# Two-layer gated trunk with memory attention, spatial mixing and three-branch attention

A Trainium2 kernel in raw Bass, and a series of changes to it. Each change is traced through the code, then its result is given.

SP streams 112 weight chunks per layer into the four-slot ring `raw`; ACT copies each chunk into `w_hi`, the DVE forms the remainder in `w_lo`, and the PE multiplies with three products per pair in `three`. Each layer walks 56 blocks of two chunks, with most results alternating between the PSUM banks `pj[0]` and `pj[1]`, and `halves` interleaves the chunks of `OUT0` and `OUT1`. From block `CZ0` on, sixteen attention units run as a pipeline beside the projections: `score`, `maxima`, `exps`, `weigh`, `turn`, `copy_turned` and `values`. The `BR` blocks are combined through `mix_products`, and the `OUT` blocks are added to `xs`. Every engine runs its own program, and all order between engines comes from counting semaphores such as `lo_done`, `chunk_used`, `expd` and `mix_prod`.

## The inputs

The reference program's inputs, by name, type and shape:

~~~text
x: float32 [1, 256, 1024]
mem: float32 [1, 256, 1024]
positions: int32 [1, 256]
norm_gain: float32 [2, 1024]
w_in: float32 [2, 1024, 9240]
ln_v_gain: float32 [2, 512]
ln_v_bias: float32 [2, 512]
w_spatial: float32 [2, 4, 128, 128]
b_spatial: float32 [2, 4, 128]
cmp_pe_k: float32 [2, 32, 128]
cmp_w1_k: float32 [2, 32, 128, 128]
cmp_w2_k: float32 [2, 128, 128]
cmp_pe_v: float32 [2, 32, 128]
cmp_w1_v: float32 [2, 32, 128, 128]
cmp_w2_v: float32 [2, 128, 128]
mem_norm_gain: float32 [1024]
w_mem_kv: float32 [2, 1024, 1024]
w_branch_a: float32 [2, 512, 1024]
w_branch_b: float32 [2, 1024, 1024]
w_branch_c: float32 [2, 512, 1024]
w_out: float32 [2, 1024, 1024]
final_norm_gain: float32 [1024]
~~~

## The kernel

This version passes the check below. Parts that the changes do not touch are left out, as marked.

~~~python
from contextlib import ExitStack
import numpy as np
import concourse.bass as bass
from concourse import mybir
F32 = mybir.dt.float32
F32R = mybir.dt.float32r
I32 = mybir.dt.int32
ACT = mybir.ActivationFunctionType
ALU = mybir.AluOpType
AX = mybir.AxisListType
P = 128
D = 1024
S = 256
M = 256
DEPTH = 2
KT = D // P
HD = 128
HEADS = 8
GROUPS = 2
REP = HEADS // GROUPS
MH = 4
AW = 512
AG = 4
CB, CS = 32, 16
NCMP = 16
HALF = 16
ROT = 32
EPS = 1e-6
NEG = -1e30
SCALE = float(HD) ** -0.5
THETA = 500000.0
TWO_PI_HI = 6.28125
TWO_PI_MID = 0.0019350051879882812
TWO_PI_LO = 3.0199159819585e-07
INV_TWO_PI = 0.15915494309189535
ROUND = 12582912.0
PI_IN = 3.1415925
CW = 1024
RAW = 4
SPL = 4
LEAD = 3
BLOCKS = (["MK0", "MK1", "MV0", "MV1", "KC", "VC", "KS", "KW", "VS", "VW", "AV0", "AV1", "AU0", "AU1", "AZ0", "AZ1",
           "WK0", "WK1", "WV0", "WV1", "Q0", "Q1", "Q2", "Q3", "CQ0", "CQ1", "CZ0", "CZ1", "BZ0", "BZ1", "BZ2", "BZ3"]
          + [f"MG{i}" for i in range(12)] + [f"BR{i}" for i in range(8)] + [f"OUT{i}" for i in range(4)])
AT = {name: i for i, name in enumerate(BLOCKS)}
NB = len(BLOCKS)
NC = 2 * NB
KIND = ["".join(c for c in name if c.isalpha()) for name in BLOCKS]
TOKEN_MAJOR = ("MV", "VS", "VW", "AV", "OUT")
COPIED = ("MK", "MV", "KC", "VC", "KS", "KW", "VS", "VW", "AV", "AU", "Q", "CQ")
ROPED = ("KC", "KS", "KW", "Q")
GATED = ("AZ", "CZ", "BZ")
UNITS = ([("mem", h) for h in range(MH)]
         + [u for g in range(GROUPS) for u in ([("late", REP * g + i) for i in range(REP)]
                                              + [("early", REP * g), ("early", REP * g + 2)])])
NU = len(UNITS)
FIRST_SLOT = AT["CZ0"]
PV_OF = {}
# ... lines 59 to 61 left out
NPV = len(PV_OF)
def halves(b):
    if b in (AT["OUT0"], AT["OUT1"]):
        return [(AT["OUT0"], b - AT["OUT0"]), (AT["OUT1"], b - AT["OUT0"])]
    return [(b, 0), (b, 1)]
def count_before(kinds, b):
    return sum(k in kinds for k in KIND[:b])
BLK_HI = {AT["VS"]: 0, AT["AU0"]: 1}
CMP_DIAG = {AT["WV0"]: 0, AT["Q0"]: 1}
CMP_TANH = {AT["WV0"]: 0, AT["Q0"]: 1}
CMP_OUT = {AT["WV1"]: 0, AT["Q1"]: 1}
OA_HI = {AT["WV0"]: 0, AT["WV1"]: 1}
N_COPY, N_ROPE, N_GATED = (count_before(k, NB) for k in (COPIED, ROPED, GATED))
PAR = {}
# ... lines 76 to 79 left out
NPAR = _at
def trunk(nc, x, mem, positions, stream, par, rows, mem_gain, final_gain, rot_consts, out):
    ctx = ExitStack()
    with ctx:
        def sb(name, shape, dt=F32):
            return ctx.enter_context(nc.sbuf_tensor(name, shape, dt))
        def sem(name):
            return ctx.enter_context(nc.semaphore(name))
        def bank(name, width=512):
            return ctx.enter_context(nc.psum_tensor(name, [P, width], F32))
        memory_hi = nc.dram_tensor("memory_hi", [P, KT * M], F32, kind="Internal").ap()
        memory_lo = nc.dram_tensor("memory_lo", [P, KT * M], F32, kind="Internal").ap()
# ... lines 92 to 186 left out
        def after(eng, s, n):
            if n > 0:
                eng.wait_ge(s, n)
        def wait_block(eng, l, b):
            eng.wait_ge(chunk_used, l * NC + (2 * b + 3 if b == AT["OUT0"] else 2 * b + 2))
        def n_copied(l, name):
            return l * N_COPY + count_before(COPIED, AT[name]) + 1
        def n_roped(l, name):
            return l * N_ROPE + count_before(ROPED, AT[name]) + 1
        def n_gated(l, name):
            return l * N_GATED + count_before(GATED, AT[name]) + 1
        def wait_evacuated(eng, l, b):
# ... lines 199 to 212 left out
            elif k == "BR":
                eng.wait_ge(mix_prod, 8 * l + p - AT["BR0"] + 1)
            else:
                eng.wait_ge(x_added, 4 * l + p - AT["OUT0"] + 1)
        def key_view(part, branch):
            return keys[0:part, :, NCMP:].rearrange("p g (t b n) -> p g t b n", t=2, b=2)[:, :, :, branch, :]
        def oa_view(t):
            return ua[:, :, P * t:P * t + P]
        def probs_mem():
            return probs[:, :, :].rearrange("p a b -> p (a b)")[:, 0:512].rearrange("p (t n) -> p t n", t=2)
        def out_place(part, u):
            kind, h = UNITS[u]
            if kind == "mem":
                return part[:, 12 + h, :]
            g = h // REP
            t = 1 if kind == "late" else 0
            return part[:, 4 + REP * g:4 + REP * (g + 1), P * t:P * t + P]
        def out_source(u):
            return ot[:, 0:256] if UNITS[u][0] == "mem" else ot[:, :].rearrange("p (h n) -> p h n", h=REP)
# ... lines 232 to 239 left out
        def bank_view(b):
            v = pj[b % 2]
            if KIND[b] in ("KS", "KW"):
                return v[:, :].rearrange("p (g t n) -> p g t n", g=2, t=2)
            return v[:, :].rearrange("p (a n) -> p a n", a=2)
# ... lines 245 to 257 left out
        def _(sp):
            def chunk(c):
                if c >= RAW:
                    sp.wait_ge(lo_done, c - RAW + 1)
                sp.dma_start(raw[:, c % RAW, :], stream[c]).then_inc(raw_in[c % RAW], 16)
            sp.dma_start(mems[:, 0, :], mem[0:P, :]).then_inc(mem_in[0], 16)
            for l in range(DEPTH):
                if l:
                    wait_block(sp, l - 1, AT["BR7"])
                    if l == 1:
                        sp.wait_ge(memory_out, 32)
                    sp.dma_start(o_hi[:, 0:KT, :].rearrange("p k m -> p (k m)").bitcast(F32), memory_hi).then_inc(memory_in, 16)
                    sp.dma_start(o_lo[:, 0:KT, :].rearrange("p k m -> p (k m)").bitcast(F32), memory_lo).then_inc(memory_in, 16)
                for i in range(NC):
                    if l == 0 and i == 2:
                        sp.dma_start(xs[:, :, :], x.rearrange("(t p) d -> p t d", p=P)).then_inc(x_in, 16)
                    if i == 3:
                        after(sp, cmp_ready, 2 * l)
                        after(sp, oa_sum, 2 * l)
                        after(sp, h_lo_done, KT * (l + 1) if l else 0)
                        sp.dma_start(pars[:, :], par[l]).then_inc(pars_in, 16)
                        sp.dma_start(lnb[:, :, :], rows[l:l + 1].to_broadcast([P, 3, AW])).then_inc(pars_in, 16)
                    chunk(l * NC + i)
                    if l == 0 and i == 3:
                        sp.wait_ge(h_lo_done, KT)
                        sp.wait_ge(h_hi_done, KT)
                        sp.dma_start(memory_hi, o_hi[:, 0:KT, :].rearrange("p k m -> p (k m)").bitcast(F32)).then_inc(memory_out, 16)
                        sp.dma_start(memory_lo, o_lo[:, 0:KT, :].rearrange("p k m -> p (k m)").bitcast(F32)).then_inc(memory_out, 16)
            sp.wait_ge(oa_sum, 2 * DEPTH)
            sp.dma_start(lnb[:, 0:2, :].rearrange("p a n -> p (a n)"),
                         final_gain.to_broadcast([P, D])).then_inc(pars_in, 16)
            for t in range(2):
                sp.wait_ge(fin, t + 1)
                sp.dma_start(out[t * P:(t + 1) * P, :], xn[:, t, :]).then_inc(out_done, 16)
            sp.wait_ge(memory_out, 32)
            sp.wait_ge(out_done, 32)
        @block.tensor
        def _(pe):
            def three(dst, a_hi, a_lo, b_hi, b_lo, first, last):
                pe.matmul(dst, a_hi, b_hi, start=first, stop=False, skip_group_check=True)
                pe.matmul(dst, a_lo, b_hi, start=False, stop=False, skip_group_check=True)
                return pe.matmul(dst, a_hi, b_lo, start=False, stop=last, skip_group_check=True)
# ... lines 300 to 311 left out
            def work(l, step, part):
                c = l * NC + 2 * step + part
                b, half = halves(step)[part]
                s = c % SPL
                k = KIND[b]
                pe.wait_ge(lo_done, c + 1)
                if half == 0 and k not in ("WK", "WV"):
                    wait_evacuated(pe, l, b)
                p = pj[b % 2]
                whi, wlo = w_hi[:, s, :], w_lo[:, s, :]
                if k in ("WK", "WV"):
                    acc = sc[:, 0:512] if k == "WK" else sc[:, 512:1024]
                    o0 = 0 if k == "WK" else 4
                    bh = o_hi[:, o0:o0 + 4, :].rearrange("p a b -> p (a b)")
                    bl = o_lo[:, o0:o0 + 4, :].rearrange("p a b -> p (a b)")
                    part = 2 * (b - AT[k + "0"]) + half
                    for i in range(2):
                        l4 = 2 * part + i
                        mm = three(acc, bh[:, P * l4:P * l4 + P], bl[:, P * l4:P * l4 + P],
                                   whi[:, 512 * i:512 * i + 512], wlo[:, 512 * i:512 * i + 512],
                                   l4 == 0, l4 == 7)
                elif k in TOKEN_MAJOR:
                    ah, al = (o_hi, o_lo) if k == "MV" else (h_hi, h_lo)
                    for t in range(2):
                        for j in range(4):
                            kt = 4 * half + j
                            mm = three(p[:, 256 * t:256 * t + 256], ah[:, kt, P * t:P * t + P],
                                       al[:, kt, P * t:P * t + P], whi[:, 256 * j:256 * j + 256],
                                       wlo[:, 256 * j:256 * j + 256],
                                       half == 0 and t == 0 and j == 0, half == 1 and j == 3)
                else:
                    for j in range(KT):
                        if k == "BR":
                            kt = KT * half + j
                            ah, al = o_hi, o_lo
                            if kt < 4:
                                dst, first, last = p[:, 0:256], kt == 0, kt == 3
# ... lines 349 to 352 left out
                        else:
                            kt = j
                            ah, al = (o_hi, o_lo) if k == "MK" else (h_hi, h_lo)
                            dst, first, last = p[:, 256 * half:256 * half + 256], j == 0, j == KT - 1
                            if half == 0 and (b == AT["KC"] or (l == 0 and b == 0)):
                                pe.wait_ge(h_lo_done, KT * (l + 1 if b else 0) + kt + 1)
                        wh, wl = whi[:, P * j:P * j + P], wlo[:, P * j:P * j + P]
                        mm = three(dst, wh, wl, ah[:, kt, :], al[:, kt, :], first, last)
                mm.then_inc(chunk_used, 1)
            def branch_gates(l):
                pe.wait_ge(wg_split_lo, l + 1)
                for j in range(KT):
                    mm = three(tr[0:24, 0:S], wg_hi[:, 24 * j:24 * j + 24], wg_lo[:, 24 * j:24 * j + 24],
                               h_hi[:, j, :], h_lo[:, j, :], j == 0, j == KT - 1)
                mm.then_inc(g_mm, 1)
            def turn_gates(l):
                pe.wait_ge(g_half, l + 1)
                for t in range(2):
                    mm = pe.transpose(tc[:, 24 * t:24 * t + 24], gt[:, P * t:P * t + P], ident[0:24, 0:24])
                mm.then_inc(g_tr, 1)
# ... lines 373 to 380 left out
            def compress_sum(l, i):
                pe.wait_ge(diag_ready, 2 * l + i + 1)
                if l == 0 and i == 0:
                    pe.wait_ge(consts, 9)
                pe.wait_ge(g_ready, l + 1)
                after(pe, cmp_act, 2 * l + i)
                pe.matmul(tr[:, 0:32], diag[:, :], fold[:, :], start=True, stop=True).then_inc(cmp_sum, 1)
            def compress_out(l, i):
                pe.wait_ge(cmp_act, 2 * l + i + 1)
                if i == 0:
                    pe.matmul(tc[:, 0:32], pars[:, PAR["w2_k"]], hs[:, :], start=True, stop=True).then_inc(cmp_mm, 1)
                else:
                    pe.wait_ge(cmp_ready, 2 * l + 1)
                    for g in range(GROUPS):
                        mm = pe.matmul(tc[0:NCMP, HD * g:HD * g + HD], hs[:, NCMP * g:NCMP * g + NCMP],
                                       pars[:, PAR["w2_v"]], start=True, stop=True)
                    mm.then_inc(cmp_mm, 1)
            def score(l, u):
                kind, h = UNITS[u]
                if u == 0:
                    pe.wait_ge(diag_ready, 2 * l + 2)
                    pe.wait_ge(copied, n_copied(l, "CQ1"))
                after(pe, expd, l * NU + u)
                if l == 0 and u == 0:
                    pe.wait_ge(consts, 9)
                if kind == "mem":
                    for t in range(2):
                        mm = pe.matmul(sc[:, 256 * t:256 * t + 256], cq[:, h, P * t:P * t + P], mk[:, h, :],
                                       start=True, stop=True)
                    mm.then_inc(scores, 1)
                    return
                g = h // REP
                if u == MH:
                    pe.wait_ge(roped, n_roped(l, "Q3"))
                    pe.wait_ge(cmp_ready, 2 * l + 2)
                if kind == "late":
                    qq = q[:, h, P:2 * P]
                    pe.matmul(sc[:, 0:272], qq, keys[:, g, 0:272], start=True, stop=False)
                    pe.matmul(sc[:, 0:272], identr[:, :], neg[:, 1, :], start=False, stop=True)
                    pe.matmul(sc[:, 528:784], qq, keys[:, g, 272:528], start=True, stop=False)
                    pe.matmul(sc[:, 528:784], identr[:, :], neg[:, 0, NCMP:], start=False, stop=True).then_inc(scores, 1)
                else:
                    for j in range(2):
                        pe.matmul(sc[:, 512 * j:512 * j + 272], q[:, h + j, 0:P], keys[:, g, 0:272],
                                  start=True, stop=False)
                        mm = pe.matmul(sc[:, 512 * j:512 * j + 272], identr[:, :], neg[:, 0, :],
                                       start=False, stop=True)
                    mm.then_inc(scores, 1)
            def turn(l, u):
                kind, h = UNITS[u]
                pe.wait_ge(weighted, l * NU + u + 1)
                after(pe, pt_ready, l * NU + u)
                if kind == "mem":
# ... lines 434 to 449 left out
            def values(l, u):
                kind, h = UNITS[u]
                i = PV_OF[u]
                pe.wait_ge(pt_ready, l * NU + u + 1)
                after(pe, o_prod, l * NPV + i)
                if i == 0:
                    pe.wait_ge(oa_sum, 2 * l + 2)
                if kind == "mem":
                    for kt in range(2):
                        mm = pe.matmul(pv[:, 0:256], mv[:, kt, P * h:P * h + P], pt[:, kt, 0:256],
                                       start=kt == 0, stop=kt == 1)
                    mm.then_inc(pv_done, 1)
                    return
                g = h // REP
                tiles = (0, 1) if kind == "late" else (0,)
                first = True
                for kt in tiles:
                    for br in range(2):
                        pe.matmul(pv[:, :], vals[:, kt, br, HD * g:HD * g + HD], pt[:, 2 * br + kt, :],
                                  start=first, stop=False)
                        first = False
                pe.matmul(pv[:, :], vcmp[:, HD * g:HD * g + HD], ptc[:, :], start=False, stop=True).then_inc(pv_done, 1)
            for l in range(DEPTH):
# ... lines 473 to 476 left out
                for b in range(NB):
# ... lines 478 to 481 left out
                    if b == AT["WV0"]:
                        pe.wait_ge(blk_lo, 2 * l + 2)
                    if b == AT["BR0"]:
                        pe.wait_ge(oa_lo, 2 * (l + 1))
                        pe.wait_ge(oa_hi, 2 * (l + 1))
                    s = b - FIRST_SLOT
                    if KIND[b] == "BR":
                        if b - AT["BR0"] >= 2:
                            pe.wait_ge(mix_prod, 8 * l + b - AT["BR0"] - 1)
                        else:
                            pe.wait_ge(expd, NU * (l + 1))
                    if b == AT["OUT0"]:
                        pe.wait_ge(mix_lo, 8 * l + 4)
                    if b == AT["OUT1"]:
                        pe.wait_ge(mix_lo, 8 * (l + 1))
                    work(l, b, 0)
                    if b == AT["WK0"]:
                        spatial(l)
                    if b == AT["WV0"]:
                        compress_sum(l, 0)
                    if b == AT["WV1"]:
                        compress_out(l, 0)
                    if b == AT["Q0"]:
                        compress_sum(l, 1)
                    if b == AT["Q1"]:
                        compress_out(l, 1)
                    if s >= 2 and s - 2 in PV_OF:
                        values(l, s - 2)
                    if 0 <= s < NU:
                        score(l, s)
                    if b == AT["BR0"]:
                        pe.wait_ge(ob_lo, NPV * (l + 1))
                        pe.wait_ge(ob_hi, NPV * (l + 1))
                    work(l, b, 1)
                    if b == AT["AV0"]:
                        branch_gates(l)
                    if b == AT["AU0"]:
                        turn_gates(l)
                    if 1 <= s <= NU:
                        turn(l, s - 1)
        @block.scalar
        def _(act):
            def split(c):
                if c >= DEPTH * NC:
                    return
                act.wait_ge(raw_in[c % RAW], 16 * (c // RAW + 1))
                if c >= SPL:
                    act.wait_ge(chunk_used, c - SPL + 1)
                act.activation(w_hi[:, c % SPL, :], raw[:, c % RAW, :], ACT.Copy).then_inc(hi_done, 1)
            def square(n, src):
                if n == 1:
                    act.wait_ge(x_in, 16)
                    act.wait_ge(xn_ready, 2)
                for t in range(2):
                    if n == 0:
                        act.wait_ge(mem_in[t], 16)
                    act.activation(xn[:, t, :], src[:, t, :], ACT.Square,
                                   accum_out=sq[:, t, 0:1]).then_inc(squares, 1)
            def square_part(l, i):
                act.wait_ge(x_added, 4 * l + i + 1)
                a = 256 * i
                for t in range(2):
                    ins = act.activation(xn[:, t, a:a + 256], xs[:, t, a:a + 256], ACT.Square,
                                         accum_out=sq[:, t, i:i + 1])
                ins.then_inc(squares, 1)
            def norm_hi(n, hi, gain):
                banks = [sc[:, 0:512], sc[:, 512:1024], tr, tc]
                if n >= 2:
                    wait_block(act, n - 2, AT["OUT3"])
                for k in range(KT):
                    act.wait_ge(h_tr, 4 * n + k // 2 + 1)
                    act.activation(hi[:, k, :], banks[k // 2][:, 256 * (k % 2):256 * (k % 2) + 256], ACT.Copy,
                                   scale=gain[:, k:k + 1]).then_inc(h_hi_done, 1)
# ... lines 555 to 573 left out
            def exps(l, u):
                kind, h = UNITS[u]
                act.wait_ge(maxed, 2 * (l * NU + u + 1))
                after(act, turned, l * NU + u)
                if kind == "mem":
# ... lines 579 to 582 left out
                elif kind == "late":
                    act.activation(probs[:, 0, 0:NCMP], sc[:, 0:NCMP], ACT.Exp, bias=negmax[:, 0, 0:1],
                                   accum_out=sums[:, 0, 0:1])
                    for br in range(2):
                        a = NCMP + P * br
                        ins = act.activation(probs[:, :, a:a + P], sc2[:, :, a:a + P], ACT.Exp,
                                             bias=negmax[:, 0, br + 1:br + 2], accum_out=sums[:, 0, br + 1:br + 2])
                else:
                    for j in range(2):
                        for i, (a, e) in enumerate(((0, NCMP), (NCMP, NCMP + P), (NCMP + P, NCMP + 2 * P))):
                            ins = act.activation(probs[:, j, a:e], sc[:, 512 * j + a:512 * j + e], ACT.Exp,
                                                 bias=negmax[:, j, i:i + 1], accum_out=sums[:, j, i:i + 1])
                ins.then_inc(expd, 1)
            def copy_turned(l, u):
                kind, h = UNITS[u]
                act.wait_ge(turned, l * NU + u + 1)
                n_before = sum(1 for v in PV_OF if v < u)
                after(act, pv_done, l * NPV + n_before)
# ... lines 601 to 612 left out
                act.activation(dst, trv, ACT.Copy)
                act.activation(ptc[:, P * hh:P * (hh + n)], tc[0:NCMP, P * hh:P * (hh + n)],
                               ACT.Copy).then_inc(pt_ready, 1)
            def out_hi(l, u):
                i = PV_OF[u]
                act.wait_ge(o_prod, l * NPV + i + 1)
                act.activation(out_place(o_hi, u), out_source(u), ACT.Copy).then_inc(ob_hi, 1)
            def mix_high(l, i):
                act.wait_ge(mix_add, 2 * (8 * l + i + 1))
                act.activation(h_hi[:, i, :], mix[:, 0, :], ACT.Copy).then_inc(mix_hi, 1)
            act.dma_start(mems[:, 1, :], mem[P:2 * P, :]).then_inc(mem_in[1], 16)
            act.dma_start(mgain[:, :], mem_gain).then_inc(consts_in, 16)
            act.dma_start(rc[:, :], rot_consts).then_inc(consts_in, 16)
            act.dma_start(pos, positions.to_broadcast([ROT, S])).then_inc(consts_in, 16)
            act.wait_ge(consts, 1)
            square(0, mems)
            split(0)
            for c in range(1, LEAD):
                split(c)
            act.wait_ge(consts_in, 48)
            norm_hi(0, o_hi, mgain)
            square(1, xs)
            act.wait_ge(angle, 10)
            act.activation(rot[:, 0:S], sinb[:, :], ACT.Sin)
            act.activation(rot[:, S:2 * S], cosb[:, :], ACT.Sin).then_inc(trig, 1)
            for l in range(DEPTH):
                for b in range(NB):
                    c = l * NC + 2 * b
                    s = b - FIRST_SLOT
                    split(c + LEAD)
                    if 2 <= s < NU + 2:
                        copy_turned(l, s - 2)
                    if b > 0:
                        first_half(l, b - 1)
# ... lines 647 to 659 left out
                    if b in BLK_HI:
                        i = BLK_HI[b]
                        act.wait_ge(blk_ready, 6 * l + 3 * i + 3)
                        if l == 0 and i == 0:
                            act.wait_ge(memory_out, 32)
                        act.activation(o_hi[:, 4 * i:4 * i + 4, :].rearrange("p a b -> p (a b)"),
                                       blk.rearrange("p l g n -> p (l g n)"), ACT.Copy).then_inc(blk_hi, 1)
                    if b in CMP_DIAG:
# ... lines 668 to 686 left out
                    if b in OA_HI:
                        t = OA_HI[b]
                        act.wait_ge(oa_prod, 2 * l + t + 1)
                        act.activation(o_hi[:, 0:4, P * t:P * t + P], oa_view(t), ACT.Copy).then_inc(oa_hi, 1)
                    if 0 <= s < NU:
                        exps(l, s)
                    if s - 2 in PV_OF:
                        out_hi(l, s - 2)
                    if 1 <= b - AT["BR0"] <= 8:
                        mix_high(l, b - AT["BR0"] - 1)
                    if b == AT["OUT2"]:
                        square_part(l, 0)
# ... lines 699 to 703 left out
        def _(dve):
            swap = [(i + HALF) % ROT for i in range(ROT)]
            def split(c):
                if c >= DEPTH * NC:
                    return
                dve.wait_ge(hi_done, c + 1)
                if c >= SPL:
                    dve.wait_ge(chunk_used, c - SPL + 1)
                dve.tensor_tensor(w_lo[:, c % SPL, :], raw[:, c % RAW, :], w_hi[:, c % SPL, :].bitcast(F32),
                                  ALU.subtract).then_inc(lo_done, 1)
            def normalise(n, src, dst):
                for t in range(2):
                    dve.wait_ge(rstd_ready, 2 * n + t + 1)
                    dve.tensor_scalar(dst[:, t, :], src[:, t, :], rstd[:, t:t + 1], None, ALU.mult)\
                       .then_inc(xn_ready, 1)
            def row_sums(n):
                for t in range(2):
                    dve.wait_ge(squares, 2 * n + t + 1 if n < 2 else 4 * n)
                    after(dve, rstd_ready, 2 * n)
                    dve.tensor_reduce(ss[:, t:t + 1], sq[:, t, :], AX.X, ALU.add).then_inc(summed, 1)
            def norm_lo(n, hi, lo, gain):
                banks = [sc[:, 0:512], sc[:, 512:1024], tr, tc]
                for k in range(KT):
                    dve.wait_ge(h_hi_done, KT * n + k - k % 2 + 2)
                    dve.scalar_tensor_tensor(lo[:, k, :], banks[k // 2][:, 256 * (k % 2):256 * (k % 2) + 256],
                                             gain[:, k:k + 1], hi[:, k, :].bitcast(F32), ALU.mult,
                                             ALU.subtract).then_inc(h_lo_done, 1)
            def shuffle(l, b):
                i = l * N_ROPE + count_before(ROPED, b)
                dve.wait_ge(copied, n_copied(l, BLOCKS[b]))
                after(dve, roped, i)
                t, r, _, _ = rope_view(b)
                dve.stream_shuffle(r, t, swap).then_inc(shuffled, 1)
# ... lines 737 to 760 left out
            def layernorm_scale(l):
                dve.wait_ge(v_stats, 4 * l + 4)
                dve.wait_ge(lstd_step, 2 * l + 2)
                for t in range(2):
                    dve.tensor_scalar(vn[:, t, :], vn[:, t, :], mvar[:, t, 0:1], lstd[:, t:t + 1], ALU.subtract,
                                      ALU.mult).then_inc(vn_scaled, 1)
            def mix_products(l, i):
                b = AT["BR0"] + i
                wait_block(dve, l, b)
                dve.wait_ge(tanh_m, 12 * (l + 1))
                after(dve, mix_lo, 8 * l + i)
                after(dve, mix_hi, 8 * l + i)
                for br in range(2):
                    dve.scalar_tensor_tensor(mix[:, br, :], gates[:, KT * br + i, :], 1.0,
                                             pj[b % 2][:, 256 * br:256 * br + 256], ALU.add, ALU.mult)
                a = 512 * (b % 2)
                dve.scalar_tensor_tensor(mix[:, 2, :], gates[:, 2 * KT + i, :], 1.0, sc[:, a:a + 256],
                                         ALU.add, ALU.mult).then_inc(mix_prod, 1)
            def add_out(l, i):
                b = AT["OUT0"] + i
                wait_block(dve, l, b)
                xv = xs[:, :, 256 * i:256 * i + 256]
                dve.tensor_tensor(xv, pj[b % 2][:, :].rearrange("p (t n) -> p t n", t=2), xv, ALU.add)\
                   .then_inc(x_added, 1)
            def maxima(l, u):
                kind, h = UNITS[u]
                dve.wait_ge(scores, l * NU + u + 1)
                after(dve, expd, l * NU + u)
                if kind == "mem":
# ... lines 790 to 803 left out
            def weigh(l, u):
                kind, h = UNITS[u]
                n = 2 * (l * NU + u)
                dve.wait_ge(expd, l * NU + u + 1)
                if kind == "mem":
                    dve.reciprocal(weight[:, 0, 0:2], sums[:, 0, 0:2]).then_inc(wstep, 2)
                    dve.wait_ge(wstep, n + 2)
                    pm = probs_mem()
                    for t in range(2):
                        ins = dve.tensor_scalar(pm[:, t, :], pm[:, t, :], weight[:, 0, t:t + 1], None, ALU.mult)
                    ins.then_inc(weighted, 1)
                    return
                late = kind == "late"
                m = 1 if late else 2
                tile = 1 if late else 0
                dve.reciprocal(weight[:, 0:m, :], sums[:, 0:m, :]).then_inc(wstep, 1)
                dve.wait_ge(wstep, n + 1)
                dve.tensor_tensor(weight[:, 0:m, :], weight[:, 0:m, :],
                                  bgate[:, tile, 3 * h:3 * h + 3 * m].rearrange("p (m n) -> p m n", m=m),
                                  ALU.mult).then_inc(wstep, 1)
                dve.wait_ge(wstep, n + 2)
                for j in range(m):
                    dve.scalar_tensor_tensor(probs[:, j, 0:NCMP], probs[:, j, 0:NCMP], weight[:, j, 0:1],
                                             keep[:, tile, :], ALU.mult, ALU.mult)
                    for br in range(2):
                        a = NCMP + P * br
                        v = probs[:, :, a:a + P] if late else probs[:, j, a:a + P]
                        ins = dve.tensor_scalar(v, v, weight[:, j, br + 1:br + 2], None, ALU.mult)
                ins.then_inc(weighted, 1)
# ... lines 833 to 840 left out
                    dve.scalar_tensor_tensor(ot[:, 0:256], pv[:, 0:256], 0.25, zc[:, h, :], ALU.mult, ALU.mult)\
                       .then_inc(o_prod, 1)
                    return
                dve.wait_ge(gated, n_gated(l, "BZ3"))
                g = h // REP
                t = 1 if kind == "late" else 0
                dve.scalar_tensor_tensor(ot[:, :].rearrange("p (h n) -> p h n", h=REP),
                                         pv[:, :].rearrange("p (h n) -> p h n", h=REP), 0.25,
                                         zb[:, REP * g:REP * g + REP, P * t:P * t + P], ALU.mult, ALU.mult)\
                   .then_inc(o_prod, 1)
            row_sums(0)
            normalise(0, mems, mems)
            for c in range(LEAD):
                split(c)
            norm_lo(0, o_hi, o_lo, mgain)
            row_sums(1)
            ang, turns = rot[:, 0:S], rot[:, S:2 * S]
            dve.wait_ge(consts_in, 48)
            dve.tensor_copy(cosb[:, :], pos).then_inc(angle, 1)
            dve.wait_ge(angle, 1)
            dve.tensor_scalar(ang, cosb[:, :], rc[:, 0:1], None, ALU.mult).then_inc(angle, 1)
            dve.wait_ge(angle, 2)
            dve.tensor_scalar(turns, ang, INV_TWO_PI, ROUND, ALU.mult, ALU.add).then_inc(angle, 1)
            dve.wait_ge(angle, 3)
            dve.tensor_scalar(turns, turns, ROUND, None, ALU.subtract).then_inc(angle, 1)
            for i, part in enumerate((TWO_PI_HI, TWO_PI_MID, TWO_PI_LO)):
                dve.wait_ge(angle, 4 + i)
                dve.scalar_tensor_tensor(ang, turns, -part, ang, ALU.mult, ALU.add).then_inc(angle, 1)
            dve.wait_ge(angle, 7)
            dve.tensor_scalar(sinb[:, :], ang, PI_IN, -PI_IN, ALU.min, ALU.max).then_inc(angle, 1)
            dve.wait_ge(angle, 8)
            dve.scalar_tensor_tensor(cosb[:, :], sinb[:, :], -1.0, sinb[:, :], ALU.mult, ALU.max).then_inc(angle, 1)
            dve.wait_ge(angle, 9)
            dve.tensor_scalar(cosb[:, :], cosb[:, :], -1.0, float(np.pi / 2), ALU.mult, ALU.add).then_inc(angle, 1)
            dve.wait_ge(trig, 1)
            dve.tensor_copy(cosb[:, :], rot[:, S:2 * S]).then_inc(tables, 1)
            dve.tensor_scalar(sinb[:, :], rot[:, 0:S], rc[:, 1:2], None, ALU.mult).then_inc(tables, 1)
            for l in range(DEPTH):
                for b in range(NB):
                    c = l * NC + 2 * b
                    s = b - FIRST_SLOT
                    split(c + LEAD)
                    if b == AT["MK0"] and l:
                        row_sums(1 + l)
                    if b == AT["MK1"]:
                        normalise(1 + l, xs, xn)
                    if b == AT["MV1"]:
                        norm_lo(1 + l, h_hi, h_lo, pars[:, PAR["gain"]])
                    if 1 <= s <= NU:
                        weigh(l, s - 1)
                    if 1 <= b - AT["BR0"] <= 8:
                        mix_products(l, b - AT["BR0"] - 1)
                    if 2 <= b - AT["OUT0"]:
                        add_out(l, b - AT["OUT0"] - 1)
                    split(c + LEAD + 1)
                    if 0 <= s < NU:
                        maxima(l, s)
                    if b > 0 and KIND[b - 1] in ROPED:
                        shuffle(l, b - 1)
                    if b > 0 and KIND[b - 1] in GATED:
                        gate(l, b - 1)
                    if s - 2 in PV_OF:
                        out_product(l, s - 2)
# ... lines 904 to 937 left out
        def _(pool):
# ... lines 939 to 973 left out
            def split_blocks(l, i):
                pool.wait_ge(blk_hi, 2 * l + i + 1)
                pool.tensor_tensor(o_lo[:, 4 * i:4 * i + 4, :].rearrange("p a b -> p (a b)"),
                                   blk.rearrange("p l g n -> p (l g n)"),
                                   o_hi[:, 4 * i:4 * i + 4, :].rearrange("p a b -> p (a b)").bitcast(F32),
                                   ALU.subtract).then_inc(blk_lo, 1)
            pool.memset(ident[:, :], 0.0).then_inc(const_step, 1)
            pool.memset(fold[:, :], 0.0).then_inc(const_step, 1)
            pool.memset(keep[:, :, :], 1.0).then_inc(const_step, 1)
            pool.memset(ot[:, :], 0.0).then_inc(const_step, 1)
            pool.memset(minus_half[:, :], -0.5).then_inc(const_step, 1)
            pool.memset(sq[:, :, :], 0.0).then_inc(consts, 1)
            pool.wait_ge(const_step, 5)
            pool.affine_select(out=ident[:, :], in_=ident[:, :], compare_op=ALU.not_equal, fill=1.0, base=0,
                               pattern=[[-1, P]], channel_multiplier=1).then_inc(consts, 1)
            inverse_root(0)
            for j in range(4):
                pool.affine_select(out=fold[:, :], in_=fold[:, :], compare_op=ALU.not_equal, fill=1.0,
                                   base=-32 * j, pattern=[[-1, 32]], channel_multiplier=1).then_inc(const_step, 1)
                pool.wait_ge(const_step, 6 + j)
            mv0 = ot[:, 0:2 * NCMP].rearrange("p (t n) -> p t n", t=2)
            for t in range(2):
                pool.affine_select(out=mv0[:, t, :], in_=mv0[:, t, :], compare_op=ALU.is_ge, fill=NEG,
                                   base=P * t - (CB - 1), pattern=[[-CS, NCMP]],
                                   channel_multiplier=1).then_inc(const_step, 1)
                pool.affine_select(out=keep[:, t, :], in_=keep[:, t, :], compare_op=ALU.is_ge, fill=0.0,
                                   base=P * t - (CB - 1), pattern=[[-CS, NCMP]],
                                   channel_multiplier=1).then_inc(const_step, 1)
            pool.affine_select(out=ot[:, P:2 * P], in_=ot[:, P:2 * P], compare_op=ALU.is_ge, fill=NEG, base=0,
                               pattern=[[-1, P]], channel_multiplier=1).then_inc(const_step, 1)
            pool.wait_ge(const_step, 14)
            pool.wait_ge(consts, 2)
            pool.tensor_copy(identr[:, :], ident[:, :]).then_inc(consts, 1)
# ... lines 1007 to 1012 left out
            for l in range(DEPTH):
                for b in range(NB):
# ... lines 1015 to 1031 left out
                    if b == AT["AU0"]:
# ... lines 1033 to 1037 left out
                        pool.wait_ge(lstd_step, 2 * l + 1)
                        pool.tensor_tensor(lstd[:, :], lstd[:, :], minus_half[:, :], ALU.pow).then_inc(lstd_step, 1)
                    if b == AT["AZ0"]:
                        for t in range(2):
# ... lines 1042 to 1053 left out
                    if b in OA_HI:
# ... lines 1055 to 1057 left out
                        pool.tensor_tensor(o_lo[:, 0:4, P * t:P * t + P], oa_view(t),
                                           o_hi[:, 0:4, P * t:P * t + P].bitcast(F32), ALU.subtract).then_inc(oa_lo, 1)
                    if s - 2 in PV_OF:
                        u = s - 2
# ... lines 1062 to 1075 left out
def lay_out(a):
# ... lines 1077 to 1082 left out
    for i, k in enumerate(("KC", "VC", "KS", "VS", "KW", "VW")):
        start[k] = kv0 + i * GROUPS * HD
    stream = np.empty((DEPTH, NC, P, CW), np.float32)
    for l in range(DEPTH):
        for step in range(NB):
            for part, (b, half) in enumerate(halves(step)):
                k = KIND[b]
                i = int(BLOCKS[b][len(k):] or 0)
                if k in ("WK", "WV"):
                    w = (w1k if k == "WK" else w1v)[l, 8 * (2 * i + half):8 * (2 * i + half) + 8]
                    chunk = w.transpose(1, 0, 2)
                elif k == "BR":
                    w = branch[l, D * half:D * half + D, P * i:P * i + P]
                    chunk = w.reshape(KT, P, P).transpose(1, 0, 2)
                else:
                    if k in ("MK", "MV"):
                        w = w_kv[l][:, (AW if k == "MV" else 0) + 256 * i:][:, :256]
                    elif k == "OUT":
                        w = a["w_out"][l][:, 256 * i:256 * i + 256]
                    else:
                        w = w_in[l][:, start[k] + 256 * i:][:, :256]
                    if k in TOKEN_MAJOR:
                        chunk = w[512 * half:512 * half + 512].reshape(4, P, 256).transpose(1, 0, 2)
                    else:
                        chunk = w[:, P * half:P * half + P].reshape(KT, P, P).transpose(1, 0, 2)
                stream[l, 2 * step + part] = chunk.reshape(P, CW)
    par = np.empty((DEPTH, P, NPAR), np.float32)
    g0 = 3 * AW + 2 * D
    for l in range(DEPTH):
        par[l, :, PAR["gain"]] = a["norm_gain"][l].reshape(KT, P).T
        par[l, :, PAR["pe_k"]] = a["cmp_pe_k"][l].T
        par[l, :, PAR["pe_v"]] = a["cmp_pe_v"][l].T
        par[l, :, PAR["wg"]] = w_in[l][:, g0:g0 + 24].reshape(KT, P, 24).transpose(1, 0, 2).reshape(P, KT * 24)
        par[l, :, PAR["w2_k"]] = a["cmp_w2_k"][l]
        par[l, :, PAR["w2_v"]] = a["cmp_w2_v"][l]
        par[l, :, PAR["ws"]] = a["w_spatial"][l].transpose(2, 0, 1).reshape(P, AG * P)
    rows = np.stack([a["ln_v_gain"], a["ln_v_bias"], a["b_spatial"].reshape(DEPTH, AW)], axis=1)
    freq = np.float32(THETA) ** (-np.arange(0, ROT, 2, dtype=np.float32) / np.float32(ROT))
    rot_consts = np.stack([np.concatenate([freq, freq]), np.repeat(np.float32([-1, 1]), HALF)], axis=1)
    return {
        "x": a["x"].reshape(S, D), "mem": a["mem"].reshape(M, D), "positions": a["positions"].reshape(1, S),
        "stream": stream.reshape(DEPTH * NC, P, CW), "par": par, "rows": np.ascontiguousarray(rows),
        "mem_gain": np.ascontiguousarray(a["mem_norm_gain"].reshape(KT, P).T),
        "final_gain": a["final_norm_gain"].reshape(1, D), "rot_consts": rot_consts.astype(np.float32),
    }
def kernel(**inputs):
# ... lines 1129 to 1133 left out
    args = [nc.dram_tensor(k, v.shape, mybir.dt.from_np(v.dtype), kind="ExternalInput").ap()
            for k, v in arrays.items()]
    out = nc.dram_tensor("out_0", (S, D), F32, kind="ExternalOutput").ap()
    trunk(nc, *args, out)
    r = run_bass_kernel_spmd(nc, [arrays], core_ids=[0])
    return r.results[0]["out_0"].reshape(1, S, D)
~~~

## The check

Each version is built for the chip and then run in the instruction-level simulator with its race detector on. The run must end, and the outputs must be finite and agree with the reference within bounds. A version can fail by a data race (a PSUM bank conflict among them), a semaphore race, a deadlock, NaN or inf, wrong values, a read of memory that it has not written, or a refusal by the build. The simulator fills memory that was never written with NaN and refuses most reads of bytes that still belong to an earlier tile.

## Change 1, to the kernel above

~~~diff
--- before.py
+++ after.py
@@ -269,16 +269,16 @@
                     sp.dma_start(o_hi[:, 0:KT, :].rearrange("p k m -> p (k m)").bitcast(F32), memory_hi).then_inc(memory_in, 16)
                     sp.dma_start(o_lo[:, 0:KT, :].rearrange("p k m -> p (k m)").bitcast(F32), memory_lo).then_inc(memory_in, 16)
                 for i in range(NC):
-                    if l == 0 and i == 2:
+                    if l == 0 and i == 4:
                         sp.dma_start(xs[:, :, :], x.rearrange("(t p) d -> p t d", p=P)).then_inc(x_in, 16)
-                    if i == 3:
+                    if i == 4:
                         after(sp, cmp_ready, 2 * l)
                         after(sp, oa_sum, 2 * l)
                         after(sp, h_lo_done, KT * (l + 1) if l else 0)
                         sp.dma_start(pars[:, :], par[l]).then_inc(pars_in, 16)
                         sp.dma_start(lnb[:, :, :], rows[l:l + 1].to_broadcast([P, 3, AW])).then_inc(pars_in, 16)
                     chunk(l * NC + i)
-                    if l == 0 and i == 3:
+                    if l == 0 and i == 6:
                         sp.wait_ge(h_lo_done, KT)
                         sp.wait_ge(h_hi_done, KT)
                         sp.dma_start(memory_hi, o_hi[:, 0:KT, :].rearrange("p k m -> p (k m)").bitcast(F32)).then_inc(memory_out, 16)
@@ -324,9 +324,9 @@
                     o0 = 0 if k == "WK" else 4
                     bh = o_hi[:, o0:o0 + 4, :].rearrange("p a b -> p (a b)")
                     bl = o_lo[:, o0:o0 + 4, :].rearrange("p a b -> p (a b)")
-                    part = 2 * (b - AT[k + "0"]) + half
+                    pair = 2 * (b - AT[k + "0"]) + half
                     for i in range(2):
-                        l4 = 2 * part + i
+                        l4 = 2 * pair + i
                         mm = three(acc, bh[:, P * l4:P * l4 + P], bl[:, P * l4:P * l4 + P],
                                    whi[:, 512 * i:512 * i + 512], wlo[:, 512 * i:512 * i + 512],
                                    l4 == 0, l4 == 7)
@@ -505,10 +505,10 @@
                         compress_sum(l, 1)
                     if b == AT["Q1"]:
                         compress_out(l, 1)
+                    if 0 <= s < NU:
+                        score(l, s)
                     if s >= 2 and s - 2 in PV_OF:
                         values(l, s - 2)
-                    if 0 <= s < NU:
-                        score(l, s)
                     if b == AT["BR0"]:
                         pe.wait_ge(ob_lo, NPV * (l + 1))
                         pe.wait_ge(ob_hi, NPV * (l + 1))
@@ -622,15 +622,18 @@
                 act.activation(h_hi[:, i, :], mix[:, 0, :], ACT.Copy).then_inc(mix_hi, 1)
             act.dma_start(mems[:, 1, :], mem[P:2 * P, :]).then_inc(mem_in[1], 16)
             act.dma_start(mgain[:, :], mem_gain).then_inc(consts_in, 16)
+            act.wait_ge(const_step, 5)
+            act.activation(sums[:, 0, 0:2], minus_half[:, :], ACT.Square)
             act.dma_start(rc[:, :], rot_consts).then_inc(consts_in, 16)
             act.dma_start(pos, positions.to_broadcast([ROT, S])).then_inc(consts_in, 16)
             act.wait_ge(consts, 1)
             square(0, mems)
             split(0)
-            for c in range(1, LEAD):
-                split(c)
+            split(1)
             act.wait_ge(consts_in, 48)
             norm_hi(0, o_hi, mgain)
+            for c in range(2, LEAD):
+                split(c)
             square(1, xs)
             act.wait_ge(angle, 10)
             act.activation(rot[:, 0:S], sinb[:, :], ACT.Sin)
@@ -850,9 +853,11 @@
                    .then_inc(o_prod, 1)
             row_sums(0)
             normalise(0, mems, mems)
-            for c in range(LEAD):
+            split(0)
+            split(1)
+            norm_lo(0, o_hi, o_lo, mgain)
+            for c in range(2, LEAD):
                 split(c)
-            norm_lo(0, o_hi, o_lo, mgain)
             row_sums(1)
             ang, turns = rot[:, 0:S], rot[:, S:2 * S]
             dve.wait_ge(consts_in, 48)
@@ -879,6 +884,8 @@
                 for b in range(NB):
                     c = l * NC + 2 * b
                     s = b - FIRST_SLOT
+                    if b == AT["OUT0"]:
+                        mix_products(l, 7)
                     split(c + LEAD)
                     if b == AT["MK0"] and l:
                         row_sums(1 + l)
@@ -888,7 +895,7 @@
                         norm_lo(1 + l, h_hi, h_lo, pars[:, PAR["gain"]])
                     if 1 <= s <= NU:
                         weigh(l, s - 1)
-                    if 1 <= b - AT["BR0"] <= 8:
+                    if 1 <= b - AT["BR0"] < 8:
                         mix_products(l, b - AT["BR0"] - 1)
                     if 2 <= b - AT["OUT0"]:
                         add_out(l, b - AT["OUT0"] - 1)
~~~

The change delays several SP transfers, puts chunk 2's splits after `norm_hi` and `norm_lo`, swaps `score` with `values`, moves `mix_products(l, 7)`, adds an early activation into `sums`, and renames a local. Two things are to be checked: whether the start-up waits on `h_lo_done`, `hi_done` and `lo_done` form no cycle, and whether `score` waits on nothing that needs the `values` call now behind it.

SP loads chunks 0 to 3 with no wait, because `c >= RAW` first holds at 4, and issues `xs`, `pars` and `lnb` before chunk 4. ACT runs `split(0)`, `split(1)`, `norm_hi`, `split(2)`. The DVE needs `hi_done` 2 for its first two splits, `h_hi_done` 8 for `norm_lo`, then `hi_done` 3. SP's chunk 6 waits for `lo_done` 3, and only after it for `h_lo_done` 8. `square(1, xs)`, which waits for `x_in`, is behind `split(2)`. Every count comes from earlier in this chain.

`score(l, u)` waits for `exps(l, u - 1)`. Ahead of that, ACT has `copy_turned(l, u - 3)`, which counts `pv_done` for units below `u - 3`, and `out_hi(l, u - 4)`; the DVE has `out_product(l, u - 4)`. The PE issued the values of unit `u - 4` at slot `u - 2`, while the call now behind `score` is for `u - 2`.

`mix_products(l, 7)` runs once, as `< 8` ends the others at 6. By then the DVE has split chunk 106, and `BR7` needs 103. The early activation waits for the five memsets that raise `const_step`, `minus_half` among them.

Verdict: it passes the check.

Result: the version passed the check.

## Change 2, on top of change 1

~~~diff
--- before.py
+++ after.py
@@ -853,11 +853,9 @@
                    .then_inc(o_prod, 1)
             row_sums(0)
             normalise(0, mems, mems)
-            split(0)
-            split(1)
+            for c in range(LEAD):
+                split(c)
             norm_lo(0, o_hi, o_lo, mgain)
-            for c in range(2, LEAD):
-                split(c)
             row_sums(1)
             ang, turns = rot[:, 0:S], rot[:, S:2 * S]
             dve.wait_ge(consts_in, 48)
~~~

The change makes the DVE run its first `LEAD` splits in one loop ahead of `norm_lo(0, ...)`, while the ACT engine keeps its split of chunk 2 after `norm_hi`. Two things are to be checked: whether `hi_done` can reach 3 without anything that `norm_lo` produces, and whether `h_lo_done` reaches the counts that the PE and SP wait for without a cycle.

ACT's start-up order is `split(0)`, `split(1)`, `act.wait_ge(consts_in, 48)`, `norm_hi(0, o_hi, mgain)`, `split(2)`. The DVE's loop asks for `hi_done` 1, 2 and 3, so its last split stands behind all eight steps of `norm_hi`. Those wait for `h_tr` 1 to 4, one count for each of `sc[:, 0:512]`, `sc[:, 512:1024]`, `tr` and `tc`. Each bank holds two of the eight tiles, so none is refilled and none has to be read by `norm_lo` first. `split(2)` needs chunk 2, which SP loads without a wait, and 2 is below `SPL`, so no `chunk_used` is asked. `hi_done` reaches 3 before `norm_lo` starts.

`norm_lo` then finds every `h_hi_done` count up to 8 met and raises `h_lo_done` to 8. The PE's first `work` waits for `lo_done` 1 and then `h_lo_done` 1 to 8. SP passes chunks 4, 5 and 6 at `lo_done` 1, 2 and 3, then waits for `h_lo_done` 8. The three splits and `norm_lo` wait for neither of those two, so the chain runs one way.

Verdict: it passes the check.

Result: the version passed the check.

## Change 3, to the kernel above

~~~diff
--- before.py
+++ after.py
@@ -269,9 +269,9 @@
                     sp.dma_start(o_hi[:, 0:KT, :].rearrange("p k m -> p (k m)").bitcast(F32), memory_hi).then_inc(memory_in, 16)
                     sp.dma_start(o_lo[:, 0:KT, :].rearrange("p k m -> p (k m)").bitcast(F32), memory_lo).then_inc(memory_in, 16)
                 for i in range(NC):
-                    if l == 0 and i == 2:
+                    if l == 0 and i == 4:
                         sp.dma_start(xs[:, :, :], x.rearrange("(t p) d -> p t d", p=P)).then_inc(x_in, 16)
-                    if i == 3:
+                    if i == 4:
                         after(sp, cmp_ready, 2 * l)
                         after(sp, oa_sum, 2 * l)
                         after(sp, h_lo_done, KT * (l + 1) if l else 0)
@@ -622,6 +622,8 @@
                 act.activation(h_hi[:, i, :], mix[:, 0, :], ACT.Copy).then_inc(mix_hi, 1)
             act.dma_start(mems[:, 1, :], mem[P:2 * P, :]).then_inc(mem_in[1], 16)
             act.dma_start(mgain[:, :], mem_gain).then_inc(consts_in, 16)
+            act.wait_ge(const_step, 5)
+            act.activation(sums[:, 0, 0:2], minus_half[:, :], ACT.Square)
             act.dma_start(rc[:, :], rot_consts).then_inc(consts_in, 16)
             act.dma_start(pos, positions.to_broadcast([ROT, S])).then_inc(consts_in, 16)
             act.wait_ge(consts, 1)
~~~

The change moves the loads of `xs`, `pars` and `lnb` to just before chunk 4 and adds an early activation from `minus_half` into `sums`. Two things are to be checked: whether SP's waits on `h_lo_done` and `h_hi_done`, now ahead of the layer 0 loads, depend on none of them, and whether the write to `sums` follows the memset of `minus_half` and precedes the first `exps`.

After chunk 3 SP runs `sp.wait_ge(h_lo_done, KT)` and `sp.wait_ge(h_hi_done, KT)`; the loads of `xs`, `pars` and `lnb` follow at `i == 4`. The eight `h_hi_done` come from `norm_hi(0, o_hi, mgain)`, ahead of which ACT needs `mems`, chunks 0 to 2, already issued, and `consts_in` 48 from its own three transfers. The eight `h_lo_done` come from `norm_lo(0, o_hi, o_lo, mgain)`, behind `normalise(0, mems, mems)` and three splits. Source and gain are `mems` and `mgain`. The wait for `x_in` is in `square(1, xs)`, behind `norm_hi`, and `row_sums(1)` is behind `norm_lo`. No wait leads back to the moved loads.

Five memsets raise `const_step`, the fifth fills `minus_half`, and Pool raises it again only after its own wait for 5. ACT's queue is strict FIFO, as the Trainium skill's TensorE page states. `exps(0, 0)` also waits for `maxed`, hence for `scores`, hence for `work(0, 26, 0)` with `lo_done` 53, which needs ACT splits queued behind the early activation. `weigh` reads `sums` after `expd`.

Verdict: it passes the check.

Result: the version passed the check.

## Change 4, on top of change 1

~~~diff
--- before.py
+++ after.py
@@ -884,8 +884,6 @@
                 for b in range(NB):
                     c = l * NC + 2 * b
                     s = b - FIRST_SLOT
-                    if b == AT["OUT0"]:
-                        mix_products(l, 7)
                     split(c + LEAD)
                     if b == AT["MK0"] and l:
                         row_sums(1 + l)
~~~

The change removes the call of `mix_products(l, 7)` at the top of the DVE's `OUT0` step and leaves the condition `1 <= b - AT["BR0"] < 8` as it is. Two things are to be checked: whether the DVE calls `mix_products` for all eight `BR` blocks in each layer, and whether `mix_prod` and `mix_lo` reach the counts that the PE waits for.

`BR0` is block 44, so `1 <= b - AT["BR0"] < 8` holds at blocks 45 to 51 and calls `mix_products` with `i` from 0 to 6. The version it starts from made call 7 at the top of the `OUT0` step, and that call is gone. In layer 0 `mix_prod` stops at 7.

At step 52 the PE's `work(0, 52, 0)` uses chunk 104 and leaves `chunk_used` at 105. `work(0, 52, 1)` is `OUT1`, half 0, in `pj[1]`, the bank that `BR7`, block 51, filled. The printed `BR` line of `wait_evacuated` asks `mix_prod` for 51 - 44 + 1 = 8, and the PE stops. ACT's `split(109)`, queued behind `mix_high(0, 7)`, needs `chunk_used` 106, so `hi_done` never reaches 110. The DVE's `split(109)`, first in its step 53, waits for that 110, and SP's chunk 113 waits for `lo_done` 110.

The next `mix_products` belongs to layer 1, behind `split(109)` on the DVE. The PE waits for the DVE, the DVE for ACT's `split(109)`, and that split for the PE. The wait for `mix_lo` 8 at `OUT1` lies behind this stop.

Verdict: it deadlocks.

Result: the version deadlocked.

~~~text
DeadlockException: Deadlock detected!
simulate(): machine quiescent with 44 timeline(s) still parked — deadlock:
  core 0 I-287: parked on SemWait { wait: SyncWait { sync_type: semaphore, id: 113, ant_name: Some("lo_done"), wait_mode: sem_ge_imm, wait_value: Some(110), wait_reg: None }, receive_overhead_ns: 0 }
  core 0 I-3400: parked on DeviceAcquire { device: Engine { engine: PE, component: WAIT_STAGE }, role: OTHER, parts: DeviceParts { mask: 65535, mode: 0 } }
  core 0 I-3400: parked on SemWait { wait: SyncWait { sync_type: semaphore, id: 174, ant_name: Some("mix_prod"), wait_mode: sem_ge_imm, wait_value: Some(8), wait_reg: None }, receive_overhead_ns: 29 }
  core 0 I-3401: parked on DeviceAcquire { device: Engine { engine: PE, component: WAIT_STAGE }, role: OTHER, parts: DeviceParts { mask: 65535, mode: 0 } }
[cut]
~~~
